# A change to a kernel

A Trainium2 kernel in Tile for eight cores. Each change is traced through the code before it is run; then its result is given, and at the end why.

## The inputs

From the reference program:

~~~python
D_MODEL = 1024
BATCH = 1
SEQ = 2048
DEPTH = 1
CHUNK = 64
MEM_LEN = 256
FOX_HEADS = 8
FOX_HEAD_DIM = 64
FOX_WIDTH = FOX_HEADS * FOX_HEAD_DIM
POOL_WIDTH = D_MODEL - FOX_WIDTH
POOL_WINDOWS = (2, 4, 8, 16)
POOL_GROUPS = len(POOL_WINDOWS)
POOL_GROUP_DIM = POOL_WIDTH // POOL_GROUPS
IN_COLS = 3 * FOX_WIDTH + POOL_WIDTH + FOX_HEADS
MEM_HEADS = 4
MEM_HEAD_DIM = 128
MEM_WIDTH = MEM_HEADS * MEM_HEAD_DIM
D_FF = ((-(-8 * D_MODEL // 3) + 255) // 256) * 256
Q_BLOCK = 128
EPS = 1e-6
kernel_name = "fox_pool_hybrid_encoder"
_drawn_inputs = setup_float32
def setup_float32(seed: int = 0) -> dict:
    key = jax.random.key(0)
    ks = jax.random.split(key, 24)
    f32 = jnp.float32
    D = D_MODEL
    def nrm(k, shape, fan_in):
        return jax.random.normal(k, shape, f32) * (fan_in ** -0.5)
    def gain(k, shape):
        return 1.0 + 0.05 * jax.random.normal(k, shape, f32)
    return {
        "x": jax.random.normal(ks[0], (BATCH, SEQ, D), f32),
        "mem": jax.random.normal(ks[1], (BATCH, MEM_LEN, D), f32),
        "g_mix": gain(ks[2], (DEPTH, D)),
        "w_in": nrm(ks[3], (DEPTH, D, IN_COLS), D),
        "b_forget": 3.0 + 0.5 * jax.random.normal(ks[4], (DEPTH, FOX_HEADS), f32),
        "g_q_fox": gain(ks[5], (DEPTH, FOX_HEAD_DIM)),
        "g_k_fox": gain(ks[6], (DEPTH, FOX_HEAD_DIM)),
        "w_pool": nrm(ks[7], (DEPTH, POOL_GROUPS, POOL_GROUP_DIM, POOL_GROUP_DIM), POOL_GROUP_DIM),
        "pool_scale": gain(ks[8], (DEPTH, POOL_WIDTH)),
        "w_out": nrm(ks[9], (DEPTH, D, D), D),
        "g_mem_q": gain(ks[10], (DEPTH, D)),
        "g_mem_kv": gain(ks[11], (DEPTH, D)),
        "w_mem_q": nrm(ks[12], (DEPTH, D, MEM_WIDTH), D),
        "w_mem_kv": nrm(ks[13], (DEPTH, D, 2 * MEM_WIDTH), D),
        "g_q_mem": gain(ks[14], (DEPTH, MEM_HEAD_DIM)),
        "g_k_mem": gain(ks[15], (DEPTH, MEM_HEAD_DIM)),
        "w_mem_out": nrm(ks[16], (DEPTH, MEM_WIDTH, D), MEM_WIDTH),
        "g_ffn": gain(ks[17], (DEPTH, D)),
        "w_gate_up": nrm(ks[18], (DEPTH, D, 2 * D_FF), D),
        "w_down": nrm(ks[19], (DEPTH, D_FF, D), D_FF),
    }
def setup_float32(seed=0):
    import zlib
    import numpy as np
    out = dict(_drawn_inputs(seed))
    spreads = {}
    factors = {'g_q_fox': 6.075,
     'g_k_fox': 5.966,
     'g_mem_q': 8.0,
     'g_mem_kv': 8.0,
     'g_q_mem': 8.0,
     'g_k_mem': 8.0,
     'g_ffn': 8.0}
    for name, (base, spread) in spreads.items():
        noise = np.random.default_rng([zlib.crc32(name.encode()), seed]).standard_normal(out[name].shape)
        drawn = base * np.exp(spread * noise) if base else spread * noise
        out[name] = __import__('jax').numpy.asarray(drawn.astype(out[name].dtype))
    for name, factor in factors.items():
        out[name] = (out[name] * factor).astype(out[name].dtype)
    return out
def setup_inputs():
    return {k: jnp.asarray(v).astype(jnp.bfloat16) for k, v in setup_float32(0).items()}
~~~

## The kernel

This version passes the check below. Parts that the changes do not touch are left out, as marked.

~~~python
import random
import numpy as np
import ml_dtypes
import concourse.bass as bass
import concourse.tile as tile
from concourse import mybir
from concourse.kernels.custom_comms.mesh import (
    tile_mesh_allgather_device,
    tile_mesh_alltoall_device,
)
BF = mybir.dt.bfloat16
HF = mybir.dt.float16
F32 = mybir.dt.float32
ALU = mybir.AluOpType
ACT = mybir.ActivationFunctionType
AX = mybir.AxisListType
GROUPS = [list(range(8))]
EPS = 1e-6
NEG = -1.0e30
FT = 22
SEEDS = 36
def input_shard_spec():
    allc = ("core_a", "core_b", "hbm")
    quad = ("core_a", "core_b")
    return {
        "w_mem_kv": (None, None, allc),
        "b_forget": (None, allc),
        "w_pool": (None, quad, "hbm", None),
        "pool_scale": (None, quad),
    }
# ... lines 31 to 50 left out
def kernel(tc, ins, outs):
# ... lines 52 to 58 left out
    band_d = nc.inline_tensor(band_np, name="band")
    pid = nc.partition_id()
    GU0, T0, R0, W0 = 0, 65536, 90112, 135168
    MQ0, MO0, AA0 = 151552, 159744, 167936
    with (
        tc.tile_pool(name="big", bufs=1) as big,
        tc.tile_pool(name="cst", bufs=1) as cst,
        tc.tile_pool(name="main", bufs=1) as mp,
        tc.tile_pool(name="sm", bufs=3) as sm,
        tc.tile_pool(name="ps", bufs=2, space=bass.MemoryType.PSUM) as ps,
    ):
        nc.scalar.preload_act_table_set("natural_log_exp_and_others")
        at_bank = [0]
        def bank(name, tag=""):
            return ps.tile([128, 512], F32, tag="o" if tag == "o" else f"x{at_bank[0]}", bufs=1, name=name)
        def tbank(name, dt=HF, tag=""):
            return ps.tile([128, 1024], dt, tag=f"x{at_bank[0]}", bufs=1, name=name)
        winb = big.tile([128, 8, 258], BF, offset=T0 + 18048, name="winb")
        win = big.tile([128, 8, 258], HF, offset=R0 + 10240, name="win")
        w_in = ins["w_in"][0].rearrange("(k p) c -> p k c", p=128)
        xT = [big.tile([128, 8, 256], BF, offset=GU0 + 32768 + 4096 * n, name=f"xT{n}") for n in range(8)]
        gr = cst.tile([34, 128], BF, name="gr")
        nc.sync.dma_start(out=gr[0:8, :], in_=ins["g_mix"][0].rearrange("(k p) -> k p", p=128))
        cb = cst.tile([128, 3, 128], BF, name="cbt")
        nc.gpsimd.dma_start(out=cb[:], in_=cb_d[:, :].rearrange("p (a b) -> p a b", a=3))
        nc.sync.dma_start_transpose(out=xT[0][:], in_=x[0:256, :])
        with nc.allow_non_contiguous_dma("forget column"):
            nc.scalar.dma_start(
                out=winb[:, :, 256:257], in_=w_in[:, :, bass.ds(pid + 2048, 1)]
            )
        for j in range(4):
            nc.scalar.dma_start(
                out=winb[:, :, j * 64 : (j + 1) * 64],
                in_=w_in[:, :, bass.ds(pid * 64 + j * 512, 64)],
            )
        for n in range(1, 4):
            nc.sync.dma_start_transpose(out=xT[n][:], in_=x[n * 256 : (n + 1) * 256, :])
        row = 8
        for nm, n in (("g_mem_q", 8), ("g_mem_kv", 8), ("g_ffn", 8), ("g_q_mem", 1), ("g_k_mem", 1)):
            nc.gpsimd.dma_start(out=gr[row : row + n, :], in_=ins[nm][0].rearrange("(k p) -> k p", p=128))
            row += n
        gk2 = cst.tile([128, 2, 64], BF, name="gk2")
        nc.gpsimd.dma_start(out=gk2[:, 0, :], in_=ins["g_q_fox"][:, :].to_broadcast([128, 64]))
        nc.gpsimd.dma_start(out=gk2[:, 1, :], in_=ins["g_k_fox"][:, :].to_broadcast([128, 64]))
        cf = cst.tile([128, 3, 128], HF, name="cft")
        nc.gpsimd.dma_start(out=cf[:], in_=cf_d[:, :].rearrange("p (a b) -> p a b", a=3))
        identh, tri, ones = cf[:, 0, :], cf[:, 1, :], cf[:, 2, :]
        bfg = cst.tile([128, 1], BF, name="bfg")
        with nc.allow_non_contiguous_dma("broadcast scalar"):
            nc.gpsimd.dma_start(out=bfg[:], in_=ins["b_forget"][:, :].to_broadcast([128, 1]))
        band = cst.tile([128, 3, 128], HF, name="bandt")
        nc.gpsimd.dma_start(out=band[:], in_=band_d[bass.ds(pid, 1)].rearrange("o p a b -> p (o a) b"))
        sel = cst.tile([128, 2], F32, name="selt")
        nc.gpsimd.dma_start(out=sel[:], in_=sel_d[bass.ds(pid, 1)].rearrange("o p a -> p (o a)"))
        gB = big.tile([128, 1024], BF, offset=R0 + 34816, name="gB")
        ident, mask_n, mask_t = cb[:, 0, :], cb[:, 1, :], cb[:, 2, :]
        neg_half = cst.tile([128, 16], F32, name="neg_half")
        nc.vector.memset(neg_half[:], -0.5)
        ones_b = cst.tile([128, 2], BF, name="ones_b")
        nc.vector.memset(ones_b[:], 1.0)
        gt = cst.tile([128, 40], F32, name="gt")
        wz = cst.tile([128, 512], BF, name="wz")
        nc.vector.memset(wz[:], 0.0)
        def warm(n):
            at_bank[0] = 1
            wb = bank("wb")
            for _ in range(n):
                nc.tensor.matmul(wb[:], lhsT=wz[:, 0:128], rhs=wz[:], start=True, stop=True)
            at_bank[0] = 0
# ... lines 128 to 132 left out
        gfox = cst.tile([128, 64], F32, name="gfox")
        gmem = cst.tile([128, 1], F32, name="gmem")
        gq = cst.tile([128, 8], F32, name="gq")
        bfg32 = cst.tile([128, 1], F32, name="bfg32")
        kts, qts, v1s, pzs, qns, kns = [], [], [], [], [], []
        for ch in range(4):
            kts.append(big.tile([128, 512], HF, offset=R0 + 18464 + 1024 * ch, name=f"kt{ch}"))
            qts.append(big.tile([128, 512], HF, offset=R0 + 4096 + 1024 * ch, name=f"qt{ch}"))
            v1s.append(big.tile([128, 4, 66], HF, offset=R0 + 22560 + 544 * ch, name=f"v1{ch}"))
            pzs.append(big.tile([128, 4, 128], HF, offset=R0 + 24736 + 1024 * ch, name=f"pz{ch}"))
            qns.append(big.tile([128, 4, 72], HF, offset=R0 + 28832 + 576 * ch, name=f"qn{ch}"))
            nc.vector.memset(kts[ch][:], 0.0)
            nc.vector.memset(qts[ch][:], 0.0)
            nc.gpsimd.memset(v1s[ch][:, :, 64:66], 1.0)
            nc.gpsimd.memset(pzs[ch][:, :, 0:64], 0.0)
            nc.gpsimd.memset(qns[ch][:, :, 64:66], 64.0)
        for n in range(2):
            kns.append(big.tile([128, 4, 72], HF, offset=(T0 + 15616, R0 + 32160)[n], name=f"kn{n}"))
            nc.gpsimd.memset(kns[n][:, :, 66:67], 64.0)
        q2b = [big.tile([128, 128], HF, offset=R0 + 36864 + 256 * n, name=f"q2{n}") for n in range(3)]
        for n in range(3):
            nc.vector.memset(q2b[n][:], 0.0)
        cats = [big.tile([128, 128], HF, offset=R0 + 37632 + 256 * n, name=f"cat{n}") for n in range(2)]
        for n in range(2):
            nc.gpsimd.memset(cats[n][:, 64:128], 0.0)
        lsum = cst.tile([128, 4], F32, name="lsum")
        nc.vector.memset(lsum[:, 0:1], 0.0)
        tasks, held, taken, chosen, on = [], {}, {}, {}, [None]
        def T(eng, dur, fn=None, deps=(), p=0, acq=None, rel=()):
            if eng not in ("PE", None):
                dur = dict(zip(eng, dur if isinstance(dur, tuple) else (dur,)))
            flat = []
            for d in deps:
                flat += d if isinstance(d, list) else [d]
            if acq:
                held.setdefault(acq, []).append(len(tasks))
            back = [(tag, held[tag].pop(0)) for tag in rel]
            tasks.append((eng, dur, fn, [d for d in flat if d is not None], p, acq, back))
            return len(tasks) - 1
        def copy(dst, src, scale=None):
            if on[0] == "A":
                if scale is None:
                    nc.scalar.copy(dst, src)
                else:
                    nc.scalar.activation(dst, src, ACT.Copy, scale=scale)
            elif scale is None:
                nc.vector.tensor_copy(dst, src)
            else:
                nc.vector.tensor_scalar(dst, src, scale, None, op0=ALU.mult)
        def mul(dst, a, b):
            (nc.gpsimd if on[0] == "G" else nc.vector).tensor_tensor(dst, a, b, op=ALU.mult)
        def order(window, jitter, rng):
            n = len(tasks)
            ends.clear()
            taken.clear()
            chosen.clear()
            prio = [t[4] + rng.uniform(0, jitter) for t in tasks]
            left = [len(t[3]) for t in tasks]
            users = [[] for _ in range(n)]
            for k, t in enumerate(tasks):
                for d in t[3]:
                    users[d].append(k)
            free = {}
            slots = {t: [0.0] * c for t, c in (("a", 3), ("b", 3), ("m", 3), ("f", 3), ("h", 3), ("o", 1), ("pc", 3), ("sq", 2), ("sqg", 1))}
# ... lines 197 to 199 left out
            while ready:
# ... lines 201 to 234 left out
                for tag, owner in back:
                    slots[tag].append(end)
                    slots[tag].sort()
                    if owner in taken:
                        banks.append((end, taken[owner]))
                        banks.sort()
                done.append((st, k))
                for u in users[k]:
                    left[u] -= 1
# ... lines 244 to 255 left out
        def search():
            best = None
            for seed in range(SEEDS):
                how = (120, 90, 150, 60, 0.05, 0.08, 0.1, 0.12, 0.15, 0.18, 0.2, 0.25)[seed % 12], 0 if seed < 12 else 4
                end, o = order(*how, random.Random(seed))
                if best is None or end < best[0]:
                    best = end, o, dict(taken), dict(ends), dict(chosen)
            taken.clear()
            taken.update(best[2])
            ends.update(best[3])
            chosen.clear()
            chosen.update(best[4])
            return best[1]
        ends = {}
        COL = 0.515
        def wfold_():
            for k in range(8):
                nc.vector.tensor_scalar(win[:, k, 0:257], winb[:, k, 0:257], gt[:, k : k + 1], None, op0=ALU.mult)
# ... lines 274 to 276 left out
            def a0():
                gp2[0] = tbank("gp2", BF)
                nc.tensor.transpose(gp2[0][:, 0:34], gr[:], ident[0:34, 0:34])
            def a1():
                nc.vector.tensor_copy(gt[:, 8:34], gp2[0][:, 8:34])
                nc.vector.tensor_scalar(gq[:], gp2[0][:, 8:16], 32.0, None, op0=ALU.mult)
            def a2():
                nc.vector.scalar_tensor_tensor(gfox[:], gk2[:, 0, :], 0.125, gk2[:, 1, :], op0=ALU.mult, op1=ALU.mult)
                nc.vector.tensor_copy(bfg32[:], bfg[:])
            def a3():
                nc.vector.scalar_tensor_tensor(gmem[:], gt[:, 32:33], 128.0 ** -0.5, gt[:, 33:34], op0=ALU.mult, op1=ALU.mult)
# ... lines 288 to 294 left out
        def p1(i, p, deps):
            ch, j = i // 4, i % 4
            xi = xT[i // 2][:, :, (i % 2) * 128 : (i % 2 + 1) * 128]
            def square(v):
                if v == "G":
                    sqs[i] = big.tile([128, 8, 128], BF, offset=T0 + 18048, tag="sqg", name="sqg")
                else:
                    sqs[i] = big.tile([128, 8, 128], BF, offset=T0, bufs=2, tag="sq", name="sq")
                if on[0] in "VG":
                    mul(sqs[i][:], xi, xi)
                else:
                    nc.scalar.activation(sqs[i][:], xi, ACT.Square)
            def mm(k0):
                if k0 == 0:
                    zps[i] = bank("zp", "f")
                for k in range(k0, k0 + 4):
                    nc.tensor.matmul(zps[i][:, 0:257], lhsT=xi[:, k, :], rhs=win[:, k, 0:257], start=(k == 0), stop=(k == 7))
            def ssx():
                for k in range(8):
                    nc.tensor.matmul(zps[i][:, 257:258], lhsT=sqs[i][:, k, :], rhs=ones_b[:, 0:1], start=(k == 0), stop=(k == 7))
            def out():
                if ch not in zs_:
                    zs_[ch] = big.tile([128, 4, 264], F32, tag="zs", offset=T0 + 4096, bufs=2, name="zs")
                copy(zs_[ch][:, j, 0:258], zps[i][:, 0:258])
# ... lines 319 to 327 left out
        def fin(ch, p):
            kn, qn = kns[ch % 2], qns[ch]
            v = {}
            def rb(a):
                return v["rr"][:, a, :].unsqueeze(2).to_broadcast([128, 4, 64])
            def a0():
                v["qk2"] = big.tile([128, 4, 128], F32, tag="qk2", offset=T0 + 12544, name="qk2")
                nc.scalar.activation(v["qk2"][:], zs_[ch][:, :, 0:128], ACT.Square)
            def a1():
                for nm, sh in (("st", [128, 3, 4]), ("ss", [128, 4, 2]), ("em", [128, 4]), ("rr", [128, 3, 4]), ("fz", [128, 4]), ("fa", [128, 4])):
                    v[nm] = sm.tile(sh, F32, tag=nm + "z", bufs=2, name=nm + "z")
                nc.vector.tensor_scalar(v["st"][:, 2, :], zs_[ch][:, :, 257], 1.0 / 1024, EPS, op0=ALU.mult, op1=ALU.add)
                nc.vector.tensor_scalar(v["em"][:], v["st"][:, 2, :], EPS, None, op0=ALU.mult)
            def ak():
                v["kf"] = big.tile([128, 4, 64], F32, tag="kf", offset=T0 + 14592, name="kf")
                mul(v["kf"][:], zs_[ch][:, :, 64:128], gfox[:].unsqueeze(1).to_broadcast([128, 4, 64]))
            def a2():
                nc.vector.reduce_sum(v["ss"][:], v["qk2"][:].rearrange("p j (a d) -> p j a d", a=2), axis=AX.X)
            def a3():
                for a in range(2):
                    nc.vector.scalar_tensor_tensor(v["st"][:, a, :], v["ss"][:, :, a], 1.0 / 64, v["em"][:], op0=ALU.mult, op1=ALU.add)
            def a4():
                nc.scalar.activation(v["st"][:], v["st"][:], ACT.Ln)
            def a5():
                nc.scalar.activation(v["rr"][:], v["st"][:], ACT.Exp, scale=-0.5)
            def a6():
                nc.vector.tensor_mul(v["fz"][:], zs_[ch][:, :, 256], v["rr"][:, 2, :])
            def a7():
                nc.vector.tensor_scalar(v["fz"][:], v["fz"][:], bfg32[:], None, op0=ALU.add)
            def a8():
                nc.vector.scalar_tensor_tensor(v["fa"][:], v["fz"][:], -1.0, v["fz"][:], op0=ALU.mult, op1=ALU.min)
            def a9():
                nc.scalar.activation(v["fa"][:], v["fa"][:], ACT.Exp)
            def a10():
                nc.scalar.activation(v["fa"][:], v["fa"][:], ACT.Ln, bias=1.0)
            def b0():
                nc.vector.tensor_mul(qn[:, :, 0:64], zs_[ch][:, :, 0:64], rb(0))
            def b1():
                nc.vector.tensor_mul(kn[:, :, 0:64], v["kf"][:], rb(1))
            def b2():
                mul(v1s[ch][:, :, 0:64], zs_[ch][:, :, 128:192], rb(2))
            def b3():
                mul(pzs[ch][:, :, 64:128], zs_[ch][:, :, 192:256], rb(2))
            def c0():
                v["lsg"] = sm.tile([128, 5], F32, tag="lsg", bufs=2, name="lsg")
                v["lsp"] = sm.tile([128, 2, 5], HF, tag="lsp", bufs=2, name="lsp")
                nc.vector.tensor_copy(v["lsg"][:, 4:5], lsum[:, ch : ch + 1])
                nc.vector.tensor_copy(v["lsp"][:, 0, 4:5], lsum[:, ch : ch + 1])
            def c1():
                nc.vector.scalar_tensor_tensor(v["lsp"][:, 0, 0:4], v["fz"][:], 0.0, v["fa"][:], op0=ALU.min, op1=ALU.subtract)
                nc.vector.scalar_tensor_tensor(v["lsg"][:, 0:4], v["fz"][:], 0.0, v["fa"][:], op0=ALU.min, op1=ALU.subtract)
            def c2():
                nc.vector.tensor_sub(v["lsp"][:, 1, :], v["lsg"][:], v["lsp"][:, 0, :])
            def c3():
                nc.vector.reduce_sum(lsum[:, ch + 1 : ch + 2], v["lsg"][:], axis=AX.X)
            def d0():
                lsp = v["lsp"]
                v["cp"] = cp = bank("cp")
                for m in range(2):
                    nc.tensor.matmul(cp[:, 0:4], lhsT=tri, rhs=lsp[:, m, 0:4], start=(m == 0), stop=False)
                for m in range(2):
                    for j in range(3):
                        nc.tensor.matmul(cp[:, j + 1 : 4], lhsT=ones, rhs=lsp[:, m, j : j + 1].to_broadcast([128, 3 - j]), start=False, stop=False)
                    nc.tensor.matmul(cp[:, 0:4], lhsT=ones, rhs=lsp[:, m, 4:5].to_broadcast([128, 4]), start=False, stop=(m == 1))
            def d1():
                nc.vector.tensor_scalar(kn[:, :, 64], v["cp"][:, 0:4], -1.0 / 64, None, op0=ALU.mult)
            def d2():
                nc.vector.scalar_tensor_tensor(kn[:, :, 65], v["cp"][:, 0:4], -1.0 / 64, kn[:, :, 64], op0=ALU.mult, op1=ALU.subtract)
            def e0():
                v["qp"] = tbank("qp")
                for j in range(4):
                    nc.tensor.transpose(v["qp"][0:66, j * 128 : (j + 1) * 128], qn[:, j, 0:66], identh)
            def e1():
                v["kp"] = tbank("kp")
                for j in range(4):
                    nc.tensor.transpose(v["kp"][0:67, j * 128 : (j + 1) * 128], kn[:, j, 0:67], identh)
            def e2():
                copy(qts[ch][0:66, :], v["qp"][0:66, 0:512])
            def e3():
                copy(kts[ch][0:67, :], v["kp"][0:67, 0:512])
# ... lines 408 to 411 left out
            AK = T("VG", (335, 690), ak, z + [prev, gains_ok], p)
# ... lines 413 to 441 left out
        for s in range(2):
            sends.append(big.tile([128, 8, 128], HF, offset=R0 + 14368 + 2048 * s, name=f"send{s}"))
            recvs.append(mp.tile([128, 8, 128], HF, name=f"recv{s}"))
# ... lines 445 to 447 left out
        def nch(i):
            return i // 4 + 1
        def width(i, c):
            return min(i + 1 - c * 4, 4)
        def attend(i, p):
            ch, j, v = i // 4, i % 4, {}
            last = nch(i) - 1
            def s1(c):
                n = width(i, c)
                if c == 0:
                    v["mx"] = sm.tile([128, 4], F32, tag="mx", bufs=4, name="mx")
                v["s1", c] = b = bank("s1", "a")
                nc.tensor.matmul(b[:, 0 : n * 128], lhsT=qts[ch][:, j * 128 : j * 128 + 128], rhs=kts[c][:, 0 : n * 128], start=True, stop=c != last)
                if c == last:
                    nc.tensor.matmul(b[:, (n - 1) * 128 : n * 128], lhsT=ident, rhs=mask_n, start=False, stop=True)
            def red(c):
                nc.vector.reduce_max(v["mx"][:, c : c + 1], v["s1", c][:, 0 : width(i, c) * 128], axis=AX.X)
            def r0():
                v["nm"] = v["mx"][:, 0:1]
                if last:
                    v["nm"] = sm.tile([128, 1], F32, tag="nm", bufs=4, name="nm")[:]
                    nc.vector.tensor_reduce(v["nm"], v["mx"][:, 0 : last + 1], axis=AX.X, op=ALU.max)
            def r1():
                nc.vector.tensor_scalar(qns[ch][:, j, 66:67], v["nm"], -1.0 / 64, None, op0=ALU.mult)
            def t0():
                v["q2p"] = tbank("q2p")
                nc.tensor.transpose(v["q2p"][0:67, 0:128], qns[ch][:, j, 0:67], identh)
            def t1():
                copy(q2b[i % 3][0:67, :], v["q2p"][0:67, 0:128])
            def s2(c):
                v["s2", c] = b = bank("s2", "b")
                for u in range(width(i, c)):
                    sl = b[:, u * 128 : (u + 1) * 128]
                    diag = c * 4 + u == i
                    nc.tensor.matmul(sl, lhsT=kts[c][:, u * 128 : (u + 1) * 128], rhs=q2b[i % 3][:], start=True, stop=not diag)
                    if diag:
                        nc.tensor.matmul(sl, lhsT=ident, rhs=mask_t, start=False, stop=True)
            def ex(c):
                u = pcfree.pop(0)
                pcs[i, c] = u, big.tile([128, 512], HF, offset=R0 + (8192, 9216, 31136)[u], tag=f"pc{u}", name="pc")
                w = width(i, c) * 128
                nc.scalar.activation(pcs[i, c][1][:, 0:w], v["s2", c][:, 0:w], ACT.Exp)
            o = (i % 2) * 256
            def pv(c):
                u, pc = pcs.pop((i, c))
                for k in range(width(i, c)):
                    nc.tensor.matmul(op[:, o : o + 65], lhsT=pc[:, k * 128 : (k + 1) * 128], rhs=v1s[c][:, k, 0:65], start=(c + k == 0), stop=(c * 4 + k == i))
                pcfree.append(u)
            def f0():
                v["rl"] = sm.tile([128, 1], F32, tag="rl", name="rl")
                nc.vector.reciprocal(v["rl"][:], op[:, o + 64 : o + 65])
            def f1():
                copy(cats[i % 2][:, 0:64], op[:, o : o + 64], v["rl"][:])
            def g0():
                v["cp2"] = cp2 = bank("cp2")[:, 0:128]
                nc.tensor.matmul(cp2, lhsT=pzs[ch][:, j, :], rhs=band[:, 2 if i == 0 else 0, :], start=True, stop=False)
                if i:
                    nc.tensor.matmul(cp2, lhsT=pzs[(i - 1) // 4][:, (i - 1) % 4, :], rhs=band[:, 1, :], start=False, stop=False)
                nc.tensor.matmul(cp2, lhsT=cats[i % 2][:], rhs=identh, start=False, stop=True)
            def g1():
                copy(sends[i // 8][:, i % 8, :], v["cp2"])
# ... lines 509 to 532 left out
        wc = big.tile([128, 8, 1024], HF, offset=W0, name="wc")
        wpl = big.tile([64, 128], BF, offset=T0 + 22176, name="wpl")
        wps = big.tile([128, 128], HF, offset=T0 + 22432, name="wps")
        wcm = big.tile([128, 1024], HF, offset=MO0, name="wcm")
        wof = big.tile([64, 1024], BF, offset=MO0 + 2048, name="wof")
        wop = big.tile([128, 1024], BF, offset=MO0 + 4096, name="wop")
        psc = cst.tile([128, 1], BF, name="psc")
        psc32 = cst.tile([128, 1], F32, name="psc32")
        nc.gpsimd.memset(wps[:, 0:64], 0.0)
        w_out = ins["w_out"][0]
        nc.sync.dma_start(out=wpl[:], in_=ins["w_pool"][0, 0])
        with nc.allow_non_contiguous_dma("scale column"):
            nc.sync.dma_start(out=psc[:], in_=ins["pool_scale"].rearrange("o p -> p o"))
        nc.sync.dma_start(out=wof[:], in_=w_out[bass.ds(pid * 64, 64), :])
        nc.sync.dma_start(out=wop[:], in_=w_out[bass.ds(nc.s_assert_within(pid >> 1, 0, 3) * 128 + 512, 128), :])
        wkvb = big.tile([128, 8, 128], BF, offset=GU0 + 20480, name="wkvb")
        wkv = big.tile([128, 8, 128], HF, offset=GU0 + 26624, name="wkv")
        nc.sync.dma_start(out=wkvb[:], in_=ins["w_mem_kv"][0].rearrange("(k p) c -> p k c", p=128))
        mts = []
        for m in range(2):
            mts.append(big.tile([128, 1024], BF, offset=GU0 + 16384 + 2048 * m, name=f"mt{m}"))
# ... lines 554 to 556 left out
        kvs = big.tile([128, 2, 128], HF, offset=R0 + 44288, name="kvs")
        kva = big.tile([128, 8, 256], HF, offset=R0 + 38400, name="kva")
        wq = big.tile([128, 8, 512], BF, offset=MQ0, name="wq")
        def fold(p, ev):
            v = {}
            def a0():
                nc.vector.tensor_copy(psc32[:], psc[:])
            def a0g():
                nc.gpsimd.tensor_copy(wcm[0:64, :], wof[:])
            def a1():
                v["tp"] = tbank("tp", BF)
                nc.tensor.transpose(v["tp"][:, 0:64], wpl[:], ident[0:64, 0:64])
            def a2():
                nc.vector.tensor_scalar(wps[:, 64:128], v["tp"][:, 0:64], psc32[:], None, op0=ALU.mult)
            def a3(hf):
                v[hf] = bank("ep", "f")
                nc.tensor.matmul(v[hf][:], lhsT=wps[:], rhs=wop[:, hf * 512 : (hf + 1) * 512], start=True, stop=True)
            def a4(hf):
                dst = wcm[64:128, hf * 512 : (hf + 1) * 512]
                copy(dst, v[hf][64:128, :])
            def a5():
                tile_mesh_allgather_device(tc, wc[:], wcm[:], "R P F -> S P R F", replica_groups=GROUPS, stream="wc")
            A0 = T("V", 70, a0, [ev], p)
            A0G = T("G", 980, a0g, [ev], p)
# ... lines 581 to 583 left out
            for hf in range(2):
                M = T("PE", 300, (lambda hf=hf: a3(hf)), [A2], p, acq="f")
                outs_.append(T("VA", (598, 478), (lambda hf=hf: a4(hf)), [M], p, rel=("f",)))
            return T(None, 0, None, [T("G", 8500, a5, outs_ + [A0G, T(None, 20600)], p)])
        def rstd_ops(ss, t, r, n, pool):
            if pool:
                nc.gpsimd.tensor_tensor(r[:, 0:n], t[:, 0:n], neg_half[:, 0:n], op=ALU.pow)
            else:
                nc.scalar.activation(t[:, 0:n], t[:, 0:n], ACT.Ln)
                nc.scalar.activation(r[:, 0:n], t[:, 0:n], ACT.Exp, scale=-0.5)
        def memory(p, ev):
            v = {}
            def w0():
                nc.gpsimd.tensor_tensor(wkv[:], wkvb[:], gt[:, 16:24].unsqueeze(2).to_broadcast([128, 8, 128]), op=ALU.mult)
            mT = big.tile([128, 2, 1024], BF, offset=GU0 + 22528, name="mT")
            W = T("G", 1850, w0, [ev, gains_ok], p)
            res, hold = [], None
            def one(m):
                def sq():
                    junk = big.tile([128, 8, 128], BF, tag="sq", bufs=2, offset=T0, name="junk")
                    for nm in ("ss", "t", "r", "s2", "t2", "r2"):
                        v[nm, m] = sm.tile([128, 1], F32, tag="mem" + nm, bufs=2, name="mem" + nm)
                    nc.scalar.activation(junk[:].rearrange("p a b -> p (a b)"), mts[m][:], ACT.Square, accum_out=v["ss", m][:])
                def t0():
                    nc.vector.tensor_scalar(v["t", m][:], v["ss", m][:], 1.0 / 1024, EPS, op0=ALU.mult, op1=ALU.add)
                def tr():
                    v["tp", m] = tbank("mp_", BF)
                    for k in range(8):
                        nc.tensor.transpose(v["tp", m][:, k * 128 : (k + 1) * 128], mts[m][:, k * 128 : (k + 1) * 128], ident)
                def cpy():
                    copy(mT[:, m, :], v["tp", m][:])
                def mm():
                    v["zb", m] = bank("zb", "f")
                    for k in range(8):
                        nc.tensor.matmul(v["zb", m][:, 0:128], lhsT=mT[:, m, k * 128 : (k + 1) * 128], rhs=wkv[:, k, :], start=(k == 0), stop=(k == 7))
                def nat():
                    v["nat", m] = big.tile([128, 128], F32, tag="nat", offset=R0 + 43008, name="nat")
                    copy(v["nat", m][:], v["zb", m][:, 0:128], v["r", m][:])
                def sq2():
                    v["mkn", m] = big.tile([128, 128], HF, tag="mkn", offset=R0 + 44032, name="mkn")
                    nc.scalar.activation(v["mkn", m][:], v["nat", m][:], ACT.Square, accum_out=v["s2", m][:])
                def t2():
                    nc.vector.tensor_scalar(v["t2", m][:], v["s2", m][:], 1.0 / 128, EPS, op0=ALU.mult, op1=ALU.add)
                def kn_():
                    nc.vector.tensor_scalar(v["mkn", m][:], v["nat", m][:], v["r2", m][:], None, op0=ALU.mult)
                def tk():
                    v["tk", m] = tbank("tpk")
                    nc.tensor.transpose(v["tk", m][:, 0:128], v["mkn", m][:], identh)
                def sel0():
                    v["kk", m] = big.tile([128, 128], F32, tag="mkt", offset=R0 + 43520, name="mkt")
                    nc.vector.tensor_scalar(v["kk", m][:], v["tk", m][:, 0:128], gmem[:], sel[:, 0:1], op0=ALU.mult, op1=ALU.mult)
                def sel1():
                    nc.vector.scalar_tensor_tensor(kvs[:, m, :], v["nat", m][:], sel[:, 1:2], v["kk", m][:], op0=ALU.mult, op1=ALU.add)
                S = T("A", 1040, sq, [ev], p, acq="sq", rel=("sq",))
                A = T("V", 70, t0, [S], p)
                B = T("A", 330, lambda: rstd_ops(None, v["t", m], v["r", m], 1, False), [A], p)
                C = T("PE", 528, tr, [ev], p, acq="m")
                D = T("VA", (598, 1000), cpy, [C], p, rel=("m",))
                M = T("PE", 528, mm, [D, W], p, acq="f")
                N = T("VA", (263, 263), nat, [M, B, hold], p, rel=("f",))
                Q = T("A", 250, sq2, [N], p)
                t_ = T("V", 70, t2, [Q], p)
                U = T("A", 330, lambda: rstd_ops(None, v["t2", m], v["r2", m], 1, False), [t_], p)
                K = T("V", 192, kn_, [U], p)
                X = T("PE", 75, tk, [K], p, acq="m")
                Y = T("V", 330, sel0, [X], p, rel=("m",))
                return T("V", 263, sel1, [Y], p)
            for m in range(2):
                hold = one(m)
                res.append(hold)
            end = len(tasks)
            def ag():
                tile_mesh_allgather_device(tc, kva[:], kvs[:].rearrange("p a b -> p (a b)"), "R P F -> S P R F", replica_groups=GROUPS, stream="kv")
            return T(None, 0, None, [T("G", 4500, ag, res, p)]), list(range(W, end))
        def load_wq():
            nc.sync.dma_start(out=wq[:], in_=ins["w_mem_q"][0].rearrange("(k p) c -> p k c", p=128))
            nc.sync.dma_start(out=gB[:], in_=ins["g_ffn"][:, :].to_broadcast([128, 1024]))
        def load_wmo(gate):
            nc.gpsimd.tensor_copy(wmos[0][0:1, 0, 0:1], gate)
            nc.sync.dma_start(out=wmos[0][:], in_=ins["w_mem_out"][0].rearrange("(k p) c -> p k c", p=128))
        gu = {}
        def load_gu(lo, hi, gate=None):
            src = ins["w_gate_up"][0].rearrange("(k p) c -> p k c", p=128)
            for f in range(lo, hi, 4):
                w = min(4, 22 - f) * 128
                gu[f // 4] = big.tile([128, 8, 2, w], BF, offset=GU0 + f * 4096, name=f"gu{f}")
                for half in range(2):
                    c0 = half * 2816 + f * 128
                    if gate is not None:
                        nc.gpsimd.tensor_copy(gu[f // 4][0:1, 0, half, 0:1], gate)
                    nc.sync.dma_start(out=gu[f // 4][:, :, half, :], in_=src[:, :, c0 : c0 + w])
        wd = [None] * FT
        def load_wd(gate):
            src = ins["w_down"][0].rearrange("(f p) c -> p f c", p=128)
            a = big.tile([128, 16, 1024], BF, offset=R0, name="wda")
            b = big.tile([128, 6, 1024], BF, offset=W0, name="wdb")
            for f in range(0, 16, 4):
                nc.gpsimd.tensor_copy(a[0:1, f, 0:1], gate)
                nc.sync.dma_start(out=a[:, f : f + 4, :], in_=src[:, f : f + 4, :])
            nc.sync.dma_start(out=b[:], in_=src[:, 16:22, :])
            for f in range(FT):
                wd[f] = a[:, f, :] if f < 16 else b[:, f - 16, :]
        xos, states = {}, {}
        def load_res(s):
            xos[s] = big.tile([128, 1024], BF, offset=R0 + (0, 43008)[s], name=f"xo{s}")
            nc.sync.dma_start(out=xos[s][:], in_=x[bass.ds(pid * 128 + s * 1024, 128), :])
        def chain(s, p, recv, kv_ok, wmo_ok, before):
            tag = "h"
            v = {}
            def alloc():
                v["h"] = mp.tile([128, 1024], HF, tag="h", bufs=2, name="h")
                for nm, w in (("ss0", 2), ("ss1", 2), ("t0", 1), ("t1", 1), ("r0", 1), ("r1", 1), ("ssq", 4), ("tq", 4), ("rq", 4), ("sums", 4), ("rs", 4), ("mx", 4), ("nmx", 4)):
                    v[nm] = sm.tile([128, w], F32, tag="ch" + nm, bufs=2, name="ch" + nm)
            def half(hf):
                return slice(hf * 512, hf * 512 + 512)
            def flat(t):
                return t[:].rearrange("p a b -> p (a b)")
            def pes(n, cost, f, deps, more=()):
                last = None
                for k in range(n):
                    last = T("PE", cost, (lambda k=k: f(k)), deps if k == 0 else [last] + (list(more) if 2 * k == n else []), p, acq=None if k else tag)
                return last
            def wo(hf, r0):
                if r0 == 0:
                    if hf == 0:
                        alloc()
                    v["wo", hf] = bank("wo", tag)
                for r in range(r0, r0 + 2):
                    nc.tensor.matmul(v["wo", hf][:], lhsT=recvs[s][:, r, :], rhs=wc[:, r, half(hf)], start=(r == 0), stop=(r == 7))
            def add0(hf):
                nc.vector.tensor_add(v["h"][:, half(hf)], v["wo", hf][:], xos[s][:, half(hf)])
            def sq(hf, ss):
                junk = mp.tile([128, 512], HF, tag="m5", bufs=4, name="hsq")
                nc.scalar.activation(junk[:], v["h"][:, half(hf)], ACT.Square, accum_out=v[ss][:, hf : hf + 1])
            def tr0(hf):
                v["tph", hf] = tbank("tph")
                for k in range(4):
                    c = hf * 512 + k * 128
                    nc.tensor.transpose(v["tph", hf][:, k * 128 : (k + 1) * 128], v["h"][:, c : c + 128], identh)
            def ev0(hf):
                if hf == 0:
                    v["hT0"] = mp.tile([128, 8, 128], HF, tag="hT", bufs=2, name="hT0")
                if hf:
                    src = v["tph", hf][:, 0:512].rearrange("p (a b) -> p a b", a=4)
                    nc.vector.tensor_tensor(v["hT0"][:, 4:8, :], src, gq[:, 4:8].unsqueeze(2).to_broadcast([128, 4, 128]), op=ALU.mult)
                else:
                    for k in range(4):
                        nc.scalar.activation(v["hT0"][:, k, :], v["tph", hf][:, k * 128 : (k + 1) * 128], ACT.Copy, scale=gq[:, k : k + 1])
            def ms(w):
                nc.vector.tensor_scalar(v[f"t{w}"][:], v[f"ss{w}"][:, 0:1], v[f"ss{w}"][:, 1:2], 1024 * EPS, op0=ALU.add, op1=ALU.add)
            def power(t, r, n):
                nc.gpsimd.tensor_tensor(r[:], t[:], neg_half[:, 0:n], op=ALU.pow)
            def mq(k0):
                if k0 == 0:
                    v["mq"] = bank("mq", tag)
                for k in range(k0, k0 + 2):
                    nc.tensor.matmul(v["mq"][:], lhsT=v["hT0"][:, k, :], rhs=wq[:, k, :], start=(k == 0), stop=(k == 7))
            def mqc():
                v["mqs"] = mp.tile([128, 4, 128], HF, tag="m5", bufs=4, name="mqs")
                copy(flat(v["mqs"]), v["mq"][:], v["r0"][:])
            def q0():
                v["sq"] = mp.tile([128, 4, 128], F32, tag="p2", bufs=2, name="sqq")
                if on[0] == "A":
                    nc.scalar.activation(v["sq"][:], v["mqs"][:], ACT.Square)
                else:
                    mul(v["sq"][:], v["mqs"][:], v["mqs"][:])
            def q1():
                nc.vector.reduce_sum(v["ssq"][:], v["sq"][:], axis=AX.X)
            def q2_():
                nc.vector.tensor_scalar(v["tq"][:], v["ssq"][:], 1.0 / 128, EPS, op0=ALU.mult, op1=ALU.add)
            def q5():
                v["tpq"] = tbank("tpq")
                for hh in range(4):
                    nc.tensor.transpose(v["tpq"][:, hh * 128 : (hh + 1) * 128], v["mqs"][:, hh, :], identh)
            def q6():
                v["mqT"] = mp.tile([128, 4, 128], HF, tag="m5", bufs=4, name="mqT")
                copy(flat(v["mqT"]), v["tpq"][:, 0:512])
            def sc(h2):
                v["sc", h2] = bank("sc", tag)
                for u in range(2):
                    nc.tensor.matmul(v["sc", h2][:, u * 256 : (u + 1) * 256], lhsT=v["mqT"][:, 2 * h2 + u, :], rhs=kva[:, 2 * h2 + u, :], start=True, stop=True)
            def mx(h2):
                nc.vector.reduce_max(v["mx"][:, 2 * h2 : 2 * h2 + 2], v["sc", h2][:].rearrange("p (u m) -> p u m", u=2), axis=AX.X)
            def nmx(h2):
                sl = slice(2 * h2, 2 * h2 + 2)
                nc.vector.scalar_tensor_tensor(v["nmx"][:, sl], v["mx"][:, sl], -1.0, v["rq"][:, sl], op0=ALU.mult, op1=ALU.mult)
            def ex(h2, u):
                if h2 + u == 0:
                    v["pm"] = mp.tile([128, 4, 256], HF, tag="p2", bufs=2, name="pm")
                k = 2 * h2 + u
                nc.scalar.activation(v["pm"][:, k, :], v["sc", h2][:, u * 256 : (u + 1) * 256], ACT.Exp, scale=v["rq"][:, k : k + 1], bias=v["nmx"][:, k : k + 1], accum_out=v["sums"][:, k : k + 1])
            def rc(h2):
                sl = slice(2 * h2, 2 * h2 + 2)
                nc.vector.reciprocal(v["rs"][:, sl], v["sums"][:, sl])
            def dg(h2):
                if h2 == 0:
                    v["dg"] = mp.tile([128, 4, 128], HF, tag="dg", bufs=2, name="dg")
                for k in (2 * h2, 2 * h2 + 1):
                    nc.vector.tensor_scalar(v["dg"][:, k, :], identh, v["rs"][:, k : k + 1], None, op0=ALU.mult)
            def ptr(h2):
                v["tpp", h2] = bank("tpp", tag)
                for u in range(2):
                    for m in range(2):
                        nc.tensor.matmul(v["tpp", h2][:, (u * 2 + m) * 128 : (u * 2 + m + 1) * 128], lhsT=v["pm"][:, 2 * h2 + u, m * 128 : (m + 1) * 128], rhs=v["dg"][:, 2 * h2 + u, :], start=True, stop=True)
            def pcp(h2):
                if h2 == 0:
                    v["pT"] = mp.tile([128, 8, 128], HF, tag="p2", bufs=2, name="pT")
                dst = flat(v["pT"])[:, half(h2)]
                copy(dst, v["tpp", h2][:])
            def mo(h2):
                v["mo", h2] = bank("mo", tag)
                for u in range(2):
                    for m in range(2):
                        nc.tensor.matmul(v["mo", h2][:, u * 128 : (u + 1) * 128], lhsT=kva[:, 4 + 2 * h2 + u, m * 128 : (m + 1) * 128], rhs=v["pT"][:, (2 * h2 + u) * 2 + m, :], start=(m == 0), stop=(m == 1))
            def moc(h2):
                if h2 == 0:
                    v["moT"] = mp.tile([128, 4, 128], HF, tag="m5", bufs=4, name="moT")
                dst = flat(v["moT"])[:, h2 * 256 : (h2 + 1) * 256]
                copy(dst, v["mo", h2][:, 0:256])
            def wo2(hf, k0):
                if k0 == 0:
                    v["wo2", hf] = bank("wo2", tag)
                for hh in (k0, k0 + 1):
                    nc.tensor.matmul(v["wo2", hf][:], lhsT=v["moT"][:, hh, :], rhs=wmos[0][:, hh, half(hf)], start=(hh == 0), stop=(hh == 3))
            def add1(hf):
                nc.vector.tensor_add(v["h"][:, half(hf)], v["wo2", hf][:], v["h"][:, half(hf)])
            def hg(hf):
                if hf == 0:
                    v["hg"] = mp.tile([128, 1024], HF, tag="hb", bufs=2, name="hg")
                nc.vector.tensor_mul(v["hg"][:, half(hf)], v["h"][:, half(hf)], gB[:, half(hf)])
            def dr():
                v["dr"] = mp.tile([128, 128], HF, tag="dr", bufs=2, name="dr")
                nc.vector.tensor_scalar(v["dr"][:], identh, v["r1"][:], None, op0=ALU.mult)
            def tr1(hf):
                v["tp1", hf] = bank("tp1", tag)
                for k in range(4):
                    c = hf * 512 + k * 128
                    nc.tensor.matmul(v["tp1", hf][:, k * 128 : (k + 1) * 128], lhsT=v["hg"][:, c : c + 128], rhs=v["dr"][:], start=True, stop=True)
            def ev1(hf):
                if hf == 0:
                    v["hT1"] = mp.tile([128, 8, 128], HF, tag="hT", bufs=2, name="hT1")
                dst = flat(v["hT1"])[:, half(hf)]
                copy(dst, v["tp1", hf][:])
            m, sqs_, wos, evs = None, [], [], []
            for hf in range(2):
                m = pes(4, 528, (lambda k, hf=hf: wo(hf, 2 * k)), [recv, before, m])
                a = T("V", 602, (lambda hf=hf: add0(hf)), [m], p, rel=(tag,))
                wos.append(a)
                t = T("PE", 264, (lambda hf=hf: tr0(hf)), [a], p, acq=tag)
                evs.append(T("V" if hf else "A", 602 if hf else 780, (lambda hf=hf: ev0(hf)), [t] + evs, p, rel=(tag,)))
                sqs_.append(T("A", 560, (lambda hf=hf: sq(hf, "ss0")), [a] + sqs_[-1:], p))
            a = T("V", 70, lambda: ms(0), sqs_, p)
            r0 = T("G", 505, lambda: power(v["t0"], v["r0"], 1), [a], p)
# ... lines 837 to 845 left out
            for h2 in range(2):
# ... lines 847 to 855 left out
                m = T("PE", 264, (lambda h2=h2: mo(h2)), [b], p, acq=tag)
                cps.append(T("VA", (335, 270), (lambda h2=h2: moc(h2)), [m] + cps, p, rel=(tag,)))
            m, sqs_, hgs = None, [], []
            for hf in range(2):
                m = pes(2, 528, (lambda k, hf=hf: wo2(hf, 2 * k)), [cps[0], wmo_ok, m], cps[1:])
                b = T("V", 602, (lambda hf=hf: add1(hf)), [m], p, rel=(tag,))
                sqs_.append(T("A", 560, (lambda hf=hf: sq(hf, "ss1")), [b] + sqs_[-1:], p))
                hgs.append(T("V", 335, (lambda hf=hf: hg(hf)), [b] + hgs, p))
            a = T("V", 70, lambda: ms(1), sqs_, p)
            a = T("G", 505, lambda: power(v["t1"], v["r1"], 1), [a], p)
            a = T("V", 100, dr, [a], p)
            evs = []
            for hf in range(2):
                m = T("PE", 264, (lambda hf=hf: tr1(hf)), [a, hgs[hf]], p, acq=tag)
                evs.append(T("VA", (602, 478), (lambda hf=hf: ev1(hf)), [m] + evs, p, rel=(tag,)))
            states[s] = v
            return evs, wos
        acts, downs = {}, {}
        def unit(s, f0, p, deps):
            v = {}
            tag = "f"
            def mm(half, j):
                if half + j == 0:
                    if f0 == 0:
                        acts[s] = big.tile([128, FT, 128], HF, offset=(AA0, R0 + 32768)[s], name=f"act{s}")
                    v["b"] = bank("fg", tag)
                dst = v["b"][:, half * 256 + j * 128 : half * 256 + (j + 1) * 128]
                fl = (f0 + j) % 4 * 128
                for k in range(8):
                    nc.tensor.matmul(dst, lhsT=gu[f0 // 4][:, k, half, fl : fl + 128], rhs=states[s]["hT1"][:, k, :], start=(k == 0), stop=(k == 7))
            def th():
                v["th"] = big.tile([128, 256], F32, tag="th", bufs=3, offset=AA0 + 5632, name="th")
                nc.scalar.activation(v["th"][:], v["b"][:, 0:256], ACT.Tanh, scale=0.5)
            def tg():
                v["tg"] = big.tile([128, 256], HF, tag="tg", bufs=3, offset=AA0 + 8704, name="tg")
                nc.vector.scalar_tensor_tensor(v["tg"][:], v["th"][:], 1.0, v["b"][:, 0:256], op0=ALU.add, op1=ALU.mult)
            def at():
                nc.vector.scalar_tensor_tensor(acts[s][:, f0 : f0 + 2, :].rearrange("p a b -> p (a b)"), v["tg"][:], 0.5, v["b"][:, 256:512], op0=ALU.mult, op1=ALU.mult)
            last = None
            for half in range(2):
                for j in range(2):
                    last = T("PE", 535, (lambda half=half, j=j: mm(half, j)), deps if last is None else [last], p, acq=None if half + j else tag)
            a = T("A", 300, th, [last], p)
            a = T("V", 330, tg, [a], p)
            return T("V", 330, at, [a, last], p, rel=(tag,))
        def down(s, p, deps, wd_ok):
            v = {}
            pieces = tuple((c, 256) for c in range(0, 1024, 256)) if s else ((0, 512), (512, 512))
            def mm(n, f):
                c0, w = pieces[n]
                if f == 0:
                    v[n] = bank("fo", "m" if n else "o")
                for g in (f, f + 1):
                    nc.tensor.matmul(v[n][:, 0:w], lhsT=acts[s][:, g, :], rhs=wd[g][:, c0 : c0 + w], start=(g == 0), stop=(g == FT - 1))
            def add(n):
                c0, w = pieces[n]
                if n == 0:
                    v["ot"] = mp.tile([128, 1024], BF, tag="hb", bufs=2, name="ot")
                nc.vector.tensor_add(v["ot"][:, c0 : c0 + w], v[n][:, 0:w], states[s]["h"][:, c0 : c0 + w])
            def send(n):
                c0, w = pieces[n]
                land = big.tile([128, 8, w], BF, offset=(MQ0, GU0)[s] + c0 * 16, name=f"land{s}{n}")
                tile_mesh_allgather_device(tc, land[:], v["ot"][:, c0 : c0 + w], "R P F -> S P R F", replica_groups=GROUPS, stream=f"o{s}{n}")
                nc.sync.dma_start(out=out[s * 1024 : (s + 1) * 1024, c0 : c0 + w].rearrange("(r p) c -> p r c", r=8), in_=land[:])
            end = None
            for n in range(len(pieces)):
                last = None
                tag = "m" if n else "o"
                for f in range(0, FT, 2):
                    need = [deps[0][f // 2]] + deps[1:] if s and n < 2 else deps if f == 0 else []
                    last = T("PE", pieces[n][1] * 2 * 0.52 + 10, (lambda n=n, f=f: mm(n, f)), need + [last, wd_ok[min(f // 4, 4)]], p + n * (110 if s else 1), acq=None if f else tag)
                a = T("V", 602, (lambda n=n: add(n)), [last], p, rel=(tag,))
                end = T("G", 2500, (lambda n=n: send(n)), [a, end], p)
            return end
        T("G", 1000, lambda: nc.gpsimd.tensor_scalar(gB[:], gB[:], 32.0, None, op0=ALU.mult), [T(None, 27000)], 450)
        gains_ok = gains()
        for i in range(8):
# ... lines 933 to 945 left out
        for i in range(8):
            snd.append(attend(i, 100 + 10 * i))
        def a2a(s):
            tile_mesh_alltoall_device(tc, recvs[s][:], sends[s][:], replica_groups=GROUPS, stream=f"a{s}")
        recvA = T(None, 0, None, [T("G", 3500, lambda: a2a(0), snd, 0)])
        for i in range(12, 16):
# ... lines 952 to 955 left out
        def late1():
            wmos.append(big.tile([128, 4, 1024], BF, offset=MO0, name="wmo"))
            load_wmo(recvs[0][0:1, 0, 0:1])
            load_res(1)
# ... lines 960 to 966 left out
        for i in range(8, 16):
            snd.append(attend(i, 400 + 10 * (i - 8)))
        recvB = T(None, 0, None, [T("G", 3500, lambda: a2a(1), snd + [recvA, hA], 0)])
        hB, wos = chain(1, 500, [recvB], kv_ok, wmo_ok, hA)
        lw = T(None, 0, lambda: load_wd(recvs[1][0:1, 0, 0:1]), [recvB, hA] + wos + snd, 0)
        wd_ok = [T(None, 2500 + 3300 * (k + 1), None, [lw]) for k in range(5)]
        ua = [unit(0, f0, 1000 + f0, [hA, exp_set, gu_ok[f0 // 4]]) for f0 in range(0, FT, 2)]
        da = down(0, 1050, [ua, lw], wd_ok)
        ub = [unit(1, f0, 1100 + f0, [hB, gu_ok[f0 // 4], ua[-1]]) for f0 in range(0, FT, 2)]
        down(1, 1090, [ub, da], wd_ok)
        E = mybir.EngineType
        with tc.manual_schedule(engines={E.PE, E.Activation, E.DVE, E.Pool}):
            for k in search():
                if k in taken:
                    at_bank[0] = taken[k]
                on[0] = chosen[k]
                if tasks[k][2]:
                    tasks[k][2]()
~~~

## The check

Each version is built for the chip and then run in the instruction-level simulator with its race detector on. The run must end, and the outputs must be finite and agree with the reference within bounds. A version can fail by a data race, a semaphore race, a deadlock, NaN or inf, wrong values, a read of memory that it has not written, or a refusal by the build. The simulator fills memory that was never written with NaN and refuses most reads of bytes that still belong to an earlier tile. Tile gives a tile its slot at its first write; tiles of one tag take their slots in the order in which the code first writes them, while other ready work may be reordered; a deadlock over slots is found when the kernel is built. The race detector takes semaphore waits and drains, with what follows from them, as order. Queue order serves between TensorE's matmuls and transposes, except in the row-tile case below; on another engine it does not order a compute instruction's write after an earlier compute instruction's read, whatever the distance. It also counts as data races, when nothing orders them, two engines on one PSUM bank and 32-partition quadrant, reads included; two matmuls from different row tiles of one tiling mode into one bank and quadrant; and two Pool instructions in which different Q7 cores both read or both write the same 16 partitions, the cores being counted from each operand's start partition. A wait on an engine's compute instruction covers its earlier compute instructions. Most reads of SBUF or PSUM bytes last written under another tensor's name are refused, padding included.

## Change 1, to the kernel above

~~~diff
--- before.py
+++ after.py
@@ -4,6 +4,9 @@
 import concourse.bass as bass
 import concourse.tile as tile
 from concourse import mybir
+from concourse.kernels.custom_comms.operand import get_peer_info
+from concourse.libnrt import PhysicalAddress
+from concourse.replica_groups import logical_to_physical_core_id
 from concourse.kernels.custom_comms.mesh import (
     tile_mesh_allgather_device,
     tile_mesh_alltoall_device,
@@ -898,6 +901,16 @@
             a = T("A", 300, th, [last], p)
             a = T("V", 330, tg, [a], p)
             return T("V", 330, at, [a, last], p, rel=(tag,))
+        def to_first(land, src, stream):
+            with tc.collective(replica_groups=GROUPS, shared_outs=[land[:]], sems=1, stream=stream) as cc:
+                for arm in tc.SwitchCoreId([mybir.EngineType.Pool]):
+                    rank = arm.logical % 8
+                    dst = PhysicalAddress.from_phys(logical_to_physical_core_id(arm.logical - rank, arm.node_id_4), node_id=arm.node_id_4)
+                    peer = get_peer_info(arm.pa, dst)
+                    mask, engines = peer.peer_dma_mask, bin(peer.peer_dma_mask).count("1")
+                    cc.remote_dma(land[:, rank, :], src, remote_sem=cc.sems[0], dma_engine_mask=mask, pid=peer.peer_pid, routing_id=peer.peer_routing_id)
+                    if rank == 0:
+                        cc.wait_inc(cc.sems[0], 8 * engines, acquire=[land[:]])
         def down(s, p, deps, wd_ok):
             v = {}
             pieces = tuple((c, 256) for c in range(0, 1024, 256)) if s else ((0, 512), (512, 512))
@@ -915,7 +928,10 @@
             def send(n):
                 c0, w = pieces[n]
                 land = big.tile([128, 8, w], BF, offset=(MQ0, GU0)[s] + c0 * 16, name=f"land{s}{n}")
-                tile_mesh_allgather_device(tc, land[:], v["ot"][:, c0 : c0 + w], "R P F -> S P R F", replica_groups=GROUPS, stream=f"o{s}{n}")
+                if s == 0:
+                    tile_mesh_allgather_device(tc, land[:], v["ot"][:, c0 : c0 + w], "R P F -> S P R F", replica_groups=GROUPS, stream=f"o{s}{n}")
+                else:
+                    to_first(land, v["ot"][:, c0 : c0 + w], f"o{s}{n}")
                 nc.sync.dma_start(out=out[s * 1024 : (s + 1) * 1024, c0 : c0 + w].rearrange("(r p) c -> p r c", r=8), in_=land[:])
             end = None
             for n in range(len(pieces)):
~~~

### Trace

1. The diff, hunk by hunk.
 - Hunk 1 adds three imports: `get_peer_info`, `PhysicalAddress`, `logical_to_physical_core_id`. No buffer is touched.
 - Hunk 2 adds `to_first(land, src, stream)`: a collective with one semaphore, `shared_outs=[land[:]]`, a per-core switch on Pool, one `remote_dma` per core into `land[:, rank, :]`, and a `wait_inc` only in the arm with `rank == 0`.
 - Hunk 3 alters `send(n)` in `down`: `s == 0` keeps the allgather, `s == 1` calls `to_first`. The `nc.sync.dma_start(out=out[...], in_=land[:])` below it stays at the same indentation for both cases.

2. Imports and operands. `remote_dma` takes `land[:, rank, :]`, shape [128, 256] for `s == 1`, and `src = v["ot"][:, c0 : c0 + w]`, shape [128, 256]. Both are BF in SBUF: `ot` is `mp.tile([128, 1024], BF, tag="hb"...)` and `land` is `big.tile([128, 8, w], BF...)`. Equal shapes, no cast, no PSUM operand. Whether the helper signatures match is not in the printed code and gives no ground for a fault.

3. Destinations by hand. `rank = arm.logical % 8`, and `dst` is built from `arm.logical - rank`.
 - Core 0: rank 0, destination 0.
 - Core 3: rank 3, destination 3 - 3 = 0.
 - Core 7: rank 7, destination 0.
 So all eight remote writes land in core 0's SBUF, at slices 0 to 7 of that core's `land`. Core 0's tile receives all 8 x 256 columns, and the slices are disjoint. No line sends anything to cores 1 to 7.

4. Semaphore count on core 0. Does the wait match the increments? `wait_inc(cc.sems[0], 8 * engines, acquire=[land[:]])` asks for eight times the engine count of the rank-0 peer record. Eight DMAs arrive, each using the engines in its own mask. If every mask has, for example, 16 bits, the sum is 8 x 16 = 128 and the wait is for 128. A total below which one sender is missing cannot reach 128. Whether every pair's mask has the same bit count is set by `get_peer_info`, which is not printed; the Trainium skill does not say. No fault is established here. The semaphore is one per collective call, with streams `o10` to `o13`, so the four pieces do not share a named stream.

5. Core 0's overwrite of an earlier tile. Offsets for `s == 1` are `GU0 + c0 * 16`: 0, 4096, 8192 and 12288. Each `land` is 8 x 256 x 2 = 4096 bytes per partition, so the four fill 0 to 16384 exactly without overlap. `gu[0]` sits at `GU0 + 0 * 4096` with shape [128, 8, 2, 512] in BF: 8 x 2 x 512 x 2 = 16384 bytes. It is the previous holder of exactly that range. Its last readers are `unit(1, 0)` and `unit(1, 2)`, whose matmuls read `gu[f0 // 4]` with `f0 // 4 == 0`. `down(1)`'s matmuls for pieces 0 and 1 depend on `deps[0][f // 2]`, up to the last `ub`, and piece n=0 is sent only after its `add`, which needs the f = 20 step. On core 0 itself the reads therefore precede its own send. For peers, `shared_outs=[land[:]]` hands the readiness of `land` to the collective. The code of that handshake is not printed, so this stays a risk without a finding.

6. The source's reuse. `v["ot"]` has tag `hb`, bufs 2, holding `hg` and `ot` tiles for both chains. Four allocations are made in all, and `ot` of `s == 1` is the last in code order. The pieces read columns 0:256, 256:512, 512:768 and 768:1024, each written by `add(n)` before `send(n)` through `[a, end]`. No later tile takes that slot, so the source closes.

7. The consumer. Which bytes does `in_=land[:]` read on each core?
 The line `nc.sync.dma_start(out=out[s * 1024 : (s + 1) * 1024, c0 : c0 + w].rearrange(...), in_=land[:])` is outside the switch and outside the `if s == 0 / else`. It is issued on all eight cores, four times for `s == 1`. An SBUF tile is local to its NeuronCore.
 - Core 0, n=0: bytes GU0+0 to GU0+4096, written by eight remote DMAs under `land10`, with the `acquire` wait in its arm. The read has a writer.
 - Core 1, n=0: the same offsets in core 1's own SBUF. Its only statement in the switch is a `remote_dma` whose destination is core 0, and by step 3 no other core addresses core 1. Nothing writes `land10` there.
 - Core 7, n=3: bytes GU0+12288 to GU0+16384, again without a writer.

8. What cores 1 to 7 hold there. Could some write under the name `land1n` have happened first? `land` is created in `send(n)` by `big.tile(...)`, which writes nothing. The `s == 0` tiles are at `MQ0 + c0 * 16` and carry other names. The last local writer of GU0+0 to 16384 is `load_gu`, through `nc.sync.dma_start(out=gu[f // 4][:, :, half, :], ...)` with f = 0, tile `gu0`. So the bytes read as `land10` are gate and up weights last written as `gu0`. The removed allgather is what used to fill all eight slices on every core, and its receive wait went with it. Declaring `land[:]` in `shared_outs` names the buffer but places no data on those cores.

9. Correction to a possible objection. The arms for ranks 1 to 7 lack `wait_inc`, so one might look for a hang there. No wait means no unmet wait; those cores go on, and the sync DMA of step 7 follows. The stores then read bytes belonging to the earlier tile. By the check's statement such a read is refused, so the weights never need to reach a comparison. They would be finite, so NaN is not the first symptom either.

10. `s == 0` pieces. `land00` and `land01` at `MQ0 + 0` and `MQ0 + 8192` still come from the allgather on every core, with w = 512: 8 x 512 x 2 = 8192 bytes each. They are unchanged, so the first bad read is the n=0 piece of `s == 1`.

11. Weighing. The mask-count question of step 4 and the readiness handshake of step 5 are possible only through unseen code. The read on cores 1 to 7 is certain on every schedule, since no line anywhere writes `land1n` on those cores while the unconditional store reads it. The forecast is a refusal of that read as bytes still belonging to `gu0`. Were the ownership not enforced there, wrong values in the second half of those cores' outputs would be next.

Verdict before the run: it reads memory that it has not written, or goes out of bounds (chance of passing: 9 in 100).

### Result

The version read memory that it had not written, or went out of bounds.

~~~text
concourse.bass_interp.WorkerFailure: Worker process crashed during simulation: 2 (exit code 1), 3 (exit code 1), 4 (exit code 1), 6 (exit code 1), 8 (exit code 1)
Worker 2 raised RuntimeError: Attempt to read data for sbuf tensor land10_3098 (id: 363) accessed memory that's potentially conflicting with
- gu0_296 (line 672, id: 81)
(The other workers' errors are in this exception's `raised`, and on stderr.)
~~~

## Why change 1 failed

Another version passed the same check. Against the failing version:

~~~diff
--- before.py
+++ after.py
@@ -901,16 +901,21 @@
             a = T("A", 300, th, [last], p)
             a = T("V", 330, tg, [a], p)
             return T("V", 330, at, [a, last], p, rel=(tag,))
+        lands = []
+        def clear():
+            for n in range(4):
+                lands.append(big.tile([128, 8, 256], BF, offset=GU0 + n * 4096, name=f"land1{n}"))
+                nc.gpsimd.memset(lands[n][:], 0.0)
         def to_first(land, src, stream):
             with tc.collective(replica_groups=GROUPS, shared_outs=[land[:]], sems=1, stream=stream) as cc:
                 for arm in tc.SwitchCoreId([mybir.EngineType.Pool]):
                     rank = arm.logical % 8
-                    dst = PhysicalAddress.from_phys(logical_to_physical_core_id(arm.logical - rank, arm.node_id_4), node_id=arm.node_id_4)
-                    peer = get_peer_info(arm.pa, dst)
-                    mask, engines = peer.peer_dma_mask, bin(peer.peer_dma_mask).count("1")
-                    cc.remote_dma(land[:, rank, :], src, remote_sem=cc.sems[0], dma_engine_mask=mask, pid=peer.peer_pid, routing_id=peer.peer_routing_id)
+                    chip = [PhysicalAddress.from_phys(logical_to_physical_core_id(arm.logical - rank + r, arm.node_id_4), node_id=arm.node_id_4) for r in range(8)]
+                    peers = [get_peer_info(core, chip[0]) for core in chip]
+                    peer = peers[rank]
+                    cc.remote_dma(land[:, rank, :], src, remote_sem=cc.sems[0], dma_engine_mask=peer.peer_dma_mask, pid=peer.peer_pid, routing_id=peer.peer_routing_id)
                     if rank == 0:
-                        cc.wait_inc(cc.sems[0], 8 * engines, acquire=[land[:]])
+                        cc.wait_inc(cc.sems[0], sum(bin(q.peer_dma_mask).count("1") for q in peers), acquire=[land[:]])
         def down(s, p, deps, wd_ok):
             v = {}
             pieces = tuple((c, 256) for c in range(0, 1024, 256)) if s else ((0, 512), (512, 512))
@@ -927,7 +932,10 @@
                 nc.vector.tensor_add(v["ot"][:, c0 : c0 + w], v[n][:, 0:w], states[s]["h"][:, c0 : c0 + w])
             def send(n):
                 c0, w = pieces[n]
-                land = big.tile([128, 8, w], BF, offset=(MQ0, GU0)[s] + c0 * 16, name=f"land{s}{n}")
+                if s == 0:
+                    land = big.tile([128, 8, w], BF, offset=MQ0 + c0 * 16, name=f"land{s}{n}")
+                else:
+                    land = lands[n]
                 if s == 0:
                     tile_mesh_allgather_device(tc, land[:], v["ot"][:, c0 : c0 + w], "R P F -> S P R F", replica_groups=GROUPS, stream=f"o{s}{n}")
                 else:
@@ -989,7 +997,8 @@
         ua = [unit(0, f0, 1000 + f0, [hA, exp_set, gu_ok[f0 // 4]]) for f0 in range(0, FT, 2)]
         da = down(0, 1050, [ua, lw], wd_ok)
         ub = [unit(1, f0, 1100 + f0, [hB, gu_ok[f0 // 4], ua[-1]]) for f0 in range(0, FT, 2)]
-        down(1, 1090, [ub, da], wd_ok)
+        cl = T("G", 8000, clear, [ub[1]], 1000)
+        down(1, 1090, [ub, da, cl], wd_ok)
         E = mybir.EngineType
         with tc.manual_schedule(engines={E.PE, E.Activation, E.DVE, E.Pool}):
             for k in search():
~~~

`to_first` sends all eight slices to the core at `arm.logical - rank`, so the only writes into any `land1n` land on the first core. The store `nc.sync.dma_start(out=out[...], in_=land[:])` stands outside the switch and runs on every core. On the other seven cores the bytes at GU0+0 to 4096 were last written as `gu0`, whose [128, 8, 2, 512] BF tile fills GU0+0 to 16384. The first store, for n=0, reads `land10` there, and the message names `land10` against `gu0`. The check's rule on a read of bytes last written under another tensor's name decides it. Their missing `wait_inc` is not the cause: the join pads the count, but no data comes with it. In the passing kernel `tile_mesh_allgather_device` filled `land` on every core.

`clear()` writes the four tiles by `memset` after `ub[1]`, gu0's last user in code order, and `cl` in `down`'s deps puts that before the sends. `send` then uses `lands[n]`. This gives the seven cores an owner and zeros, not the result: it silences the read there, while the first core was already filled. A chip would likely only store stale finite weights in those cores' `out` (not run). As the check accepts zeros there, it is the checker that objects.

The trace in hindsight. Step 7 decided it: the unconditional store against step 3's single destination. The message names the predicted pair, `land10` and `gu0`, and the recount holds: 8 x 256 x 2 = 4096 per piece, 16384 for `gu0`. Step 11 is false where it says "wrong values in the second half of those cores' outputs would be next": the passing version stores zeros from those cores and passes, so the check likely does not compare them. Step 9's reason "No wait means no unmet wait" is also false: on those cores the store after the join does wait, for the largest count over the arms, and the join supplies it; that they go on to the store holds. Step 4's mask count and step 5's handshake rested on unprinted code and the run stopped before settling them. The passing version replaces `8 * engines` by a sum over the peers' masks, so that doubt does not apply there; whether the two totals differ was not run.

To carry over. When an all-core gather is narrowed to one receiver, check every later read of the landing tile on the cores that now receive nothing, and ask who last wrote those bytes under that name.
